# A change to a kernel

A Trainium2 kernel in Tile. Each change is traced through the code before it is run; then its result is given, and at the end why.

## The inputs

From the reference program:

~~~python
D_MODEL = 1024
BATCH = 1
SEQ = 2048
DEPTH = 2
N_MEM = 256
BLOCK_Q = 128
MIX_WIDTH = D_MODEL
MEM_WIDTH = D_MODEL // 4
MAIN_WIDTH = MIX_WIDTH - MEM_WIDTH
MEM_HEADS = 4
MEM_DIM = MEM_WIDTH // MEM_HEADS
MLA_V = 64
MLA_HEADS = MAIN_WIDTH // MLA_V
MLA_NOPE = 64
MLA_ROPE = 32
MLA_QK = MLA_NOPE + MLA_ROPE
Q_LORA = 384
KV_LORA = 256
ROPE_THETA = 10000.0
MAX_POS_OFFSET = 4096
FOX_DIM = 64
FOX_HEADS = MAIN_WIDTH // FOX_DIM
EPS = 1e-6
N_A = (DEPTH + 1) // 2
N_B = DEPTH // 2
A_IN = Q_LORA + KV_LORA + MLA_ROPE + MEM_WIDTH + MIX_WIDTH
B_IN = 3 * MAIN_WIDTH + FOX_HEADS + MEM_WIDTH + MIX_WIDTH
kernel_name = "hybrid_mla_fox_memory_trunk"
_drawn_inputs = setup_inputs
def setup_inputs(seed: int = 0) -> dict:
    key = jax.random.key(seed)
    ks = jax.random.split(key, 16)
    f32 = jnp.float32
    def nrm(k, shape, fan_in):
        return jax.random.normal(k, shape, f32) * (fan_in ** -0.5)
    def gain(k, shape):
        return 1.0 + 0.01 * jax.random.normal(k, shape, f32)
    x = jax.random.normal(ks[0], (BATCH, SEQ, D_MODEL), f32)
    mem = jax.random.normal(ks[1], (BATCH, N_MEM, D_MODEL), f32)
    positions = (jax.random.randint(ks[2], (BATCH, 1), 0, MAX_POS_OFFSET, dtype=jnp.int32)
                 + jnp.arange(SEQ, dtype=jnp.int32)[None, :])
    return {
        "x": x,
        "mem": mem,
        "positions": positions,
        "norm_pre": gain(ks[3], (DEPTH, D_MODEL)),
        "norm_post": gain(ks[4], (DEPTH, D_MODEL)),
        "mem_norm": gain(ks[5], (D_MODEL,)),
        "w_mem_kv": nrm(ks[6], (DEPTH, D_MODEL, 2 * MEM_WIDTH), D_MODEL),
        "w_out": nrm(ks[7], (DEPTH, MIX_WIDTH, D_MODEL), MIX_WIDTH),
        "w_in_a": nrm(ks[8], (N_A, D_MODEL, A_IN), D_MODEL),
        "q_norm_a": gain(ks[9], (N_A, Q_LORA)),
        "kv_norm_a": gain(ks[10], (N_A, KV_LORA)),
        "w_q_up_a": nrm(ks[11], (N_A, Q_LORA, MLA_HEADS * MLA_QK), Q_LORA),
        "w_kv_up_a": nrm(ks[12], (N_A, KV_LORA, MLA_HEADS * (MLA_NOPE + MLA_V)), KV_LORA),
        "w_in_b": nrm(ks[13], (N_B, D_MODEL, B_IN), D_MODEL),
        "b_f": jax.random.uniform(ks[14], (N_B, FOX_HEADS), f32, 1.0, 4.0),
    }
def setup_inputs(seed=0):
    import zlib
    import numpy as np
    out = dict(_drawn_inputs(seed))
    spreads = {}
    factors = {'norm_pre': 3.072,
     'norm_post': 5.169,
     'mem_norm': 6.571,
     'q_norm_a': 7.62,
     'kv_norm_a': 4.515}
    for name, (base, spread) in spreads.items():
        noise = np.random.default_rng([zlib.crc32(name.encode()), seed]).standard_normal(out[name].shape)
        drawn = base * np.exp(spread * noise) if base else spread * noise
        out[name] = __import__('jax').numpy.asarray(drawn.astype(out[name].dtype))
    for name, factor in factors.items():
        out[name] = (out[name] * factor).astype(out[name].dtype)
    return out
~~~

## The kernel

This version passes the check below. Parts that the changes do not touch are left out, as marked.

~~~python
import math
from contextlib import ExitStack
import numpy as np
import concourse.bass as bass
import concourse.bass_isa as bass_isa
import concourse.tile as tile
from concourse import mybir
from concourse._compat import with_exitstack
F32 = mybir.dt.float32
F32R = mybir.dt.float32r
F16 = mybir.dt.float16
BF16 = mybir.dt.bfloat16
I32 = mybir.dt.int32
AF = mybir.ActivationFunctionType
ALU = mybir.AluOpType
AX = mybir.AxisListType
PSUM = bass.MemoryType.PSUM
DRAM = bass.MemoryType.DRAM
P = 128
D = 1024
S = 2048
NT = S // P
KC = D // P
G = 512
NG = S // G
HEADS = 12
DH = 64
NOPE = 64
ROPE = 32
QK = NOPE + ROPE
QL = 384
KVL = 256
NMEM = 256
MEMW = 256
# ... lines 35 to 40 stand in the diff
B_Q, B_K, B_V, B_F, B_QM, B_GATE = 0, 768, 1536, 2304, 2316, 2572
class Trunk:
    def __init__(self, tc, ins, out):
        self.tc, self.nc, self.i, self.out = tc, tc.nc, ins, out
        self.alt = 0
    def hi(self, eng, out, in_, scale=1.0):
        nc = self.nc
        if eng == "act":
            nc.scalar.activation(out, in_, AF.Copy, scale=scale)
        elif eng == "dve":
            if isinstance(scale, float) and scale == 1.0:
                nc.vector.tensor_copy(out, in_)
            else:
                nc.vector.tensor_scalar(out, in_, scale, None, op0=ALU.mult)
        else:
            nc.gpsimd.tensor_scalar(out, in_, scale, 0.0, op0=ALU.mult, op1=ALU.add)
    def lo(self, eng, out, in_, hi, scale=1.0):
        nc = self.nc
        e = nc.vector if eng == "dve" else nc.gpsimd
        if hi.dtype == F32R:
            hi = hi.bitcast(F32)
        if isinstance(scale, float) and scale == 1.0:
            e.tensor_tensor(out=out, in0=in_, in1=hi, op=ALU.subtract)
        else:
            e.scalar_tensor_tensor(out=out, in0=in_, scalar=scale, in1=hi, op0=ALU.mult, op1=ALU.subtract)
    def evac(self, out, in_):
        self.alt ^= 1
        if self.alt:
            self.nc.scalar.activation(out, in_, AF.Copy)
        else:
            self.nc.vector.tensor_copy(out, in_)
    def rstd(self, pool, ssq, n, width, bufs=None):
        nc = self.nc
        v = pool.tile([P, width], F32, name="rs_v", tag="rs_v", bufs=bufs)
        s = pool.tile([P, width], F32, name="rs_s", tag="rs_s", bufs=bufs)
        r = pool.tile([P, width], F32, name="rs_r", tag="rs_r", bufs=bufs)
        t = pool.tile([P, width], F32, name="rs_t", tag="rs_t", bufs=bufs)
        o = pool.tile([P, width], F32, name="rs_o", tag="rs_o", bufs=bufs)
        nc.vector.tensor_scalar(v, ssq, 1.0 / n, EPS, op0=ALU.mult, op1=ALU.add)
        nc.scalar.activation(s, v, AF.Sqrt)
        nc.vector.reciprocal(r, s)
        nc.vector.tensor_tensor(out=t, in0=r, in1=r, op=ALU.mult)
        nc.vector.tensor_tensor(out=t, in0=t, in1=v, op=ALU.mult)
        nc.vector.tensor_scalar(t, t, -0.5, 1.5, op0=ALU.mult, op1=ALU.add)
        nc.vector.tensor_tensor(out=o, in0=r, in1=t, op=ALU.mult)
        return o
    def mm3(self, out, pairs, start=True, stop=True):
        nc = self.nc
        n = len(pairs)
        for i, (a, b) in enumerate(pairs):
            nc.tensor.matmul(out, lhsT=a, rhs=b, start=start and i == 0, stop=stop and i == n - 1)
    def constants(self, ctx):
        tc, nc, i = self.tc, self.nc, self.i
        cp = ctx.enter_context(tc.tile_pool(name="consts", bufs=1))
        self.cp = cp
        idf = cp.tile([P, P], F32, name="idf")
        nc.gpsimd.memset(idf, 0.0)
        nc.gpsimd.affine_select(out=idf, in_=idf, compare_op=ALU.not_equal, fill=1.0, base=0,
                                pattern=[[-1, P]], channel_multiplier=1)
        idr = cp.tile([P, P], F32R, name="idr")
        nc.vector.tensor_copy(idr, idf)
        idb = cp.tile([P, P], BF16, name="idb")
        nc.vector.tensor_copy(idb, idf)
        mqk = cp.tile([P, P], BF16, name="mqk")
        nc.gpsimd.memset(mqk, 0.0)
        nc.gpsimd.affine_select(out=mqk, in_=mqk, compare_op=ALU.is_ge, fill=NEG, base=0,
                                pattern=[[-1, P]], channel_multiplier=1)
        mkq = cp.tile([P, P], BF16, name="mkq")
        nc.gpsimd.memset(mkq, 0.0)
        nc.gpsimd.affine_select(out=mkq, in_=mkq, compare_op=ALU.is_ge, fill=NEG, base=0,
                                pattern=[[1, P]], channel_multiplier=-1)
        ones = cp.tile([P, P], F32, name="ones")
        nc.gpsimd.memset(ones, 1.0)
        self.idf, self.idr, self.idb, self.mqk, self.mkq, self.ones = idf, idr, idb, mqk, mkq, ones
        dp = ctx.enter_context(tc.tile_pool(name="scratch", bufs=1, space=DRAM))
# ... lines 116 to 125 left out
        self.fr = dp.tile([HEADS, 1 + 2 * NG, S], F32R, name="frd")
        self.vs = [dp.tile([S, HEADS * DH], F32, name=f"vs{l}") for l in range(2)]
        self.qms = [[dp.tile([P, S], F32, name=f"qms{l}_{c}") for c in range(2)] for l in range(2)]
        self.gs = [[dp.tile([P, S], F32, name=f"gs{l}_{c}") for c in range(KC)] for l in range(2)]
        self.kms = [[dp.tile([P, NMEM], F32, name=f"kms{l}_{c}") for c in range(2)] for l in range(2)]
# ... lines 131 to 134 left out
    def norm_t(self, pools, src, gain, hi_out, lo_out, sizes=D):
        nc = self.nc
        xp, sp, pp = pools
# ... lines 138 to 145 left out
        for half in range(2):
            pt = pp.tile([P, 4, P], F32, name="npt", tag="npt")
            for j in range(4):
                c = half * 4 + j
                nc.tensor.transpose(pt[:, j, :], xn[:, c * P:(c + 1) * P], self.idf)
            h = hi_out[:, half * 4:half * 4 + 4, :]
            self.hi("act", h, pt)
            self.lo("dve", lo_out[:, half * 4:half * 4 + 4, :], pt, h)
    def mem_kv(self):
        tc, nc, i = self.tc, self.nc, self.i
        with tc.tile_pool(name="mk", bufs=1) as mp, tc.tile_pool(name="mkx", bufs=2) as xp, \
             tc.tile_pool(name="mks", bufs=2) as sp, \
             tc.tile_pool(name="mkp", bufs=2, space=PSUM) as pp, \
             tc.tile_pool(name="mkp2", bufs=2, space=PSUM) as p2:
# ... lines 160 to 166 left out
            for l in range(2):
# ... lines 168 to 171 left out
                for c in range(KC):
                    self.hi("pool", wh[:, c, :], w[:, c, :])
                    self.lo("dve", wl[:, c, :], w[:, c, :], wh[:, c, :])
# ... lines 175 to 192 left out
    def rope_tables(self, tp, pp):
# ... lines 194 to 206 left out
        two_pi = 2.0 * math.pi
        parts, rest = [], two_pi
        for bits in (5, 13, 21):
            c = math.floor(rest * 2.0 ** bits) / 2.0 ** bits
            parts.append(c)
            rest -= c
        parts.append(float(np.float32(rest)))
        magic = 1.5 * 2.0 ** 23
        pi = float(np.nextafter(np.float32(math.pi), np.float32(0.0)))
        for g in range(NG):
# ... lines 217 to 222 left out
            for which, dst in (("cos", self.cos), ("sin", self.sin)):
# ... lines 224 to 232 left out
                if which == "cos":
                    nc.vector.tensor_scalar(r, r, math.pi / 2, None, op0=ALU.add)
# ... lines 235 to 238 left out
                else:
                    nc.scalar.activation(o, r, AF.Sin, scale=col[:, 1:2])
                nc.sync.dma_start(out=dst[:, sl], in_=o)
    def chunk_w(self, wp, wsrc, cols, eng_lo="pool"):
        nc = self.nc
        n = sum(b - a for a, b in cols)
        w = wp.tile([P, KC, P], F32, name="cw", tag="cw")
        off = 0
        for a, b in cols:
            nc.sync.dma_start(out=w[:, :, off:off + b - a], in_=wsrc[:, a:b].rearrange("(c p) n -> p c n", p=P))
            off += b - a
# ... lines 250 to 252 left out
        self.lo(eng_lo, wl[:, :, 0:n], w[:, :, 0:n], wh[:, :, 0:n])
        return wh, wl, n
    def proj_chunk(self, wp, stp, pp, wsrc, cols, hn, sink):
        wh, wl, n = self.chunk_w(wp, wsrc, cols)
        st = stp.tile([P, S], F32, name="pst", tag="pst")
        for g in range(NG):
# ... lines 259 to 271 left out
    def prologue(self, hp, src, l):
        tc, nc, i = self.tc, self.nc, self.i
        hn = []
        for g in range(NG):
            hh = hp.tile([P, KC, G], F32R, name=f"hh{g}")
            hl = hp.tile([P, KC, G], F32R, name=f"hl{g}")
            hn.append((hh, hl))
        with tc.tile_pool(name="prx", bufs=2) as xp, tc.tile_pool(name="prs", bufs=3) as sp, \
             tc.tile_pool(name="prp", bufs=3, space=PSUM) as pp, tc.tile_pool(name="prg", bufs=1) as gp:
# ... lines 281 to 287 left out
    def proj_a(self):
        tc, nc, i = self.tc, self.nc, self.i
        w = i["w_in_a"][0]
        with tc.tile_pool(name="hn", bufs=1) as hp:
            hn = self.prologue(hp, lambda t: i["x"][0, t * P:(t + 1) * P, :], 0)
            with tc.tile_pool(name="pw", bufs=2) as wp, tc.tile_pool(name="pst", bufs=2) as stp, \
                 tc.tile_pool(name="rt", bufs=1) as tp, \
                 tc.tile_pool(name="pp", bufs=6, space=PSUM) as pp:
# ... lines 296 to 318 left out
    def up_a(self):
        tc, nc, i = self.tc, self.nc, self.i
        with tc.tile_pool(name="uw", bufs=1) as up, tc.tile_pool(name="uwr", bufs=2) as rp, \
             tc.tile_pool(name="uc", bufs=2) as cpool, tc.tile_pool(name="us", bufs=2) as sp, \
             tc.tile_pool(name="ust", bufs=3) as stp, \
             tc.tile_pool(name="upp", bufs=5, space=PSUM) as pp, tc.tile_pool(name="ups", bufs=1, space=PSUM) as pss, \
             tc.tile_pool(name="upv", bufs=2, space=PSUM) as pv:
# ... lines 326 to 332 left out
            W = {}
            for nm, n, kc in (("qn", 768, 3), ("qr", 384, 3), ("qs", 384, 3), ("kn", 768, 2), ("kv", 768, 2)):
                W[nm] = [(up.tile([P, n], F32R, name=f"w{nm}h{c}"), up.tile([P, n], F32R, name=f"w{nm}l{c}"))
                         for c in range(kc)]
            hr = ROPE // 2
            for c in range(3):
                w = rp.tile([P, HEADS, QK], F32, name="uwq", tag="uw")
                nc.sync.dma_start(out=w.rearrange("p h d -> p (h d)"), in_=i["w_q_up_a"][0, c * P:(c + 1) * P, :])
                for nm, segs, d in (("qn", ((0, NOPE, 0),), NOPE), ("qr", ((NOPE, ROPE, 0),), ROPE),
                                    ("qs", ((NOPE + hr, hr, 0), (NOPE, hr, hr)), ROPE)):
                    h, lo = (x.rearrange("p (h d) -> p h d", d=d) for x in W[nm][c])
                    for a, n, o in segs:
                        self.hi("act", h[:, :, o:o + n], w[:, :, a:a + n])
                        self.lo("dve" if nm != "qs" else "pool", lo[:, :, o:o + n], w[:, :, a:a + n], h[:, :, o:o + n])
            for c in range(2):
                w = rp.tile([P, HEADS, NOPE + DH], F32, name="uwk", tag="uw")
                nc.sync.dma_start(out=w.rearrange("p h d -> p (h d)"), in_=i["w_kv_up_a"][0, c * P:(c + 1) * P, :])
                for nm, a in (("kn", 0), ("kv", NOPE)):
                    h, lo = (x.rearrange("p (h d) -> p h d", d=DH) for x in W[nm][c])
                    self.hi("pool", h, w[:, :, a:a + DH])
                    self.lo("dve", lo, w[:, :, a:a + DH], h)
            for g in range(NG):
# ... lines 355 to 360 left out
                for c in range(5):
                    self.hi("act", ch[:, c, :], c32[:, c, :], scale=gq[:, c:c + 1])
                    self.lo("dve", cl[:, c, :], c32[:, c, :], ch[:, c, :], scale=gq[:, c:c + 1])
                rs = []
                for nm, lo_c, hi_c, n in (("q", 0, 3, QL), ("k", 3, 5, KVL)):
                    acc = sp.tile([P, G], F32, name="uacc" + nm, tag="uacc" + nm, bufs=1)
                    nc.gpsimd.tensor_tensor(out=acc, in0=c32[:, lo_c, :], in1=c32[:, lo_c, :], op=ALU.mult)
                    for c in range(lo_c + 1, hi_c):
                        t = sp.tile([P, G], F32, name="usq", tag="usq")
                        nc.gpsimd.tensor_tensor(out=t, in0=c32[:, c, :], in1=c32[:, c, :], op=ALU.mult)
                        nc.gpsimd.tensor_tensor(out=acc, in0=acc, in1=t, op=ALU.add)
                    ps = pss.tile([P, G], F32, name="uss", tag="uss")
                    nc.tensor.matmul(ps, lhsT=self.ones, rhs=acc, start=True, stop=True)
                    v = self.rstd(sp, ps, n, G, bufs=1)
                    r = sp.tile([P, G], F32, name="ur" + nm, tag="ur" + nm)
                    nc.gpsimd.tensor_scalar(r, v, 1.0, 0.0, op0=ALU.mult, op1=ALU.add)
                    rs.append(r)
# ... lines 378 to 382 left out
                def up_mm(nm, m, lo_c):
                    ps = pp.tile([P, G], F32, name="upp", tag="upp")
                    prs = []
                    for c in range(len(W[nm])):
                        h, lo = W[nm][c]
                        ms = slice(m * P, (m + 1) * P)
                        prs += [(h[:, ms], ch[:, lo_c + c, :]), (h[:, ms], cl[:, lo_c + c, :]), (lo[:, ms], ch[:, lo_c + c, :])]
# ... lines 390 to 396 left out
                for m in range(3):
                    pr = up_mm("qr", m, 0)
# ... lines 399 to 411 left out
                for t in range(4):
# ... lines 413 to 418 left out
                    for n in range(2):
# ... lines 420 to 422 left out
                        for c in range(2):
                            h, lo = W["kv"][c]
                            prs += [(ch[:, 3 + c, tsl], h[:, ns]), (ch[:, 3 + c, tsl], lo[:, ns]), (cl[:, 3 + c, tsl], h[:, ns])]
                        self.mm3(ps, prs)
                        nc.scalar.activation(st[:, ns], ps, AF.Copy, scale=rt)
                    nc.sync.dma_start(out=self.vs[0][g * G + t * P:g * G + (t + 1) * P, :], in_=st)
    def proj_b(self):
# ... lines 430 to 432 left out
        with tc.tile_pool(name="hn", bufs=1) as hp, tc.tile_pool(name="fl", bufs=1) as fp:
            hn = self.prologue(hp, lambda t: self.h1[t], 1)
            fl = fp.tile([P, NT, HEADS], F32, name="flog")
            with tc.tile_pool(name="vw", bufs=2) as wp, tc.tile_pool(name="vst", bufs=3) as stp, \
                 tc.tile_pool(name="vpp", bufs=6, space=PSUM) as pp:
                for ch in range(3):
# ... lines 439 to 443 left out
                    for c in range(KC):
                        self.hi("pool", wh[:, c], wr[:, c])
                        self.lo("pool" if ch else "dve", wl[:, c], wr[:, c], wh[:, c])
# ... lines 447 to 453 left out
                        st = stp.tile([P, VW], F32, name="vst", tag="vst")
                        self.evac(st[:, 0:nv], ps[:, 0:nv])
                        nc.sync.dma_start(out=self.vs[1][t * P:(t + 1) * P, ch * VW:ch * VW + nv], in_=st[:, 0:nv])
                        if nv < VW:
                            nc.vector.tensor_copy(fl[:, t, :], ps[:, nv:VW])
            with tc.tile_pool(name="pw", bufs=2) as wp, tc.tile_pool(name="pst", bufs=2) as stp, \
                 tc.tile_pool(name="ft", bufs=1) as tp, tc.tile_pool(name="pp", bufs=5, space=PSUM) as pp, \
                 tc.tile_pool(name="fpp", bufs=2, space=PSUM) as fpp:
                for c in range(6):
                    self.proj_plain(wp, stp, pp, w, B_K + c * P, self.kbs[c], hn)
                    if c == 0:
                        self.forget(tp, fpp, fl)
                for c in range(6):
                    self.proj_plain(wp, stp, pp, w, B_Q + c * P, self.qbs[c], hn)
                for c in range(2):
                    self.proj_plain(wp, stp, pp, w, B_QM + c * P, self.qms[1][c], hn)
                for c in range(KC):
                    self.proj_gate(wp, stp, pp, w, B_GATE + c * P, self.gs[1][c], hn)
    def forget(self, tp, fpp, fl):
        nc, i = self.nc, self.i
        bf = tp.tile([P, HEADS], F32, name="fbf")
        self.bcast_row(bf, i["b_f"][0])
        nf = NT * HEADS
        z = tp.tile([P, NT, HEADS], F32, name="fz")
        nc.vector.tensor_tensor(out=z, in0=fl, in1=bf[:, None, :].to_broadcast([P, NT, HEADS]), op=ALU.add)
        a = tp.tile([P, NT, HEADS], F32, name="fa")
        nc.vector.tensor_scalar(a, z, -1.0, None, op0=ALU.mult)
        nc.vector.tensor_tensor(out=a, in0=a, in1=z, op=ALU.min)
        e = tp.tile([P, NT, HEADS], F32, name="fe")
        nc.scalar.activation(e, a, AF.Exp)
        nc.scalar.activation(e, e, AF.Ln, bias=1.0)
        nc.vector.tensor_scalar(z, z, 0.0, None, op0=ALU.min)
        lf = tp.tile([P, NT, HEADS], F32, name="flf")
        nc.vector.tensor_tensor(out=lf, in0=z, in1=e, op=ALU.subtract)
        cum = tp.tile([P, NT, HEADS], F32, name="fcum")
        nc.vector.memset(cum[:, 0, :], 0.0)
        for t in range(1, NT):
            nc.vector.tensor_tensor(out=cum[:, t, :], in0=cum[:, t - 1, :], in1=lf[:, t - 1, :], op=ALU.add)
        tri = tp.tile([P, P], F32, name="ftri")
        nc.gpsimd.memset(tri, 1.0)
        nc.gpsimd.affine_select(out=tri, in_=tri, compare_op=ALU.is_ge, fill=0.0, base=0,
                                pattern=[[1, P]], channel_multiplier=-1)
        F = tp.tile([HEADS, S], F32, name="fF")
        for g in range(NG):
            ps = fpp.tile([HEADS, G], F32, name="fps", tag="fps")
            for j in range(4):
                t = g * 4 + j
                o = ps[:, j * P:(j + 1) * P]
                nc.tensor.matmul(o, lhsT=lf[:, t, :], rhs=tri, start=True, stop=False)
                nc.tensor.matmul(o, lhsT=cum[:, t, :], rhs=self.ones, start=False, stop=True)
            nc.vector.tensor_copy(F[:, g * G:(g + 1) * G], ps)
        one = tp.tile([HEADS, G], F32R, name="fone")
        nc.vector.tensor_copy(one, self.ones[0:HEADS, 0:1].to_broadcast([HEADS, G]))
        for b in range(NG):
            sl = slice(b * G, (b + 1) * G)
            nc.gpsimd.dma_start(out=self.fr[:, 0, sl], in_=one)
            for g in range(NG):
                d = tp.tile([HEADS, G], F32, name="fd", tag="fd")
                nc.vector.tensor_scalar(d, F[:, sl], F[:, g * G:g * G + 1], -math.sqrt(DH), op0=ALU.subtract, op1=ALU.mult)
                dh = tp.tile([HEADS, G], F32R, name="fdh", tag="fdh", bufs=2)
                nc.vector.tensor_copy(dh, d)
                dl = tp.tile([HEADS, G], F32R, name="fdl", tag="fdl", bufs=2)
                self.lo("dve", dl, d, dh)
                nc.gpsimd.dma_start(out=self.fr[:, 1 + 2 * g, sl], in_=dh)
                nc.gpsimd.dma_start(out=self.fr[:, 2 + 2 * g, sl], in_=dl)
    def attention(self, l, y):
        tc, nc = self.tc, self.nc
        with ExitStack() as ctx:
            e = ctx.enter_context
            pools = dict(
                kr=e(tc.tile_pool(name="a_kr", bufs=1)), k=e(tc.tile_pool(name="a_k", bufs=2)),
# ... lines 525 to 531 stand in the diff
            self.ap = pools
            if l == 1:
                self.qm_t, self.qb_t = [], []
                ind = pools["c"].tile([1 + 2 * NG, NG, G], F32, name="ind")
                nc.gpsimd.memset(ind, 1.0)
                for g in range(NG):
                    for lo_b, hi_b in ((-(1 + 2 * g), 0), (0, 2 + 2 * g)):
                        cm = 1 if lo_b else -1
                        base = lo_b if lo_b else hi_b
                        nc.gpsimd.affine_select(out=ind[:, g, :], in_=ind[:, g, :], compare_op=ALU.is_ge, fill=0.0,
                                                base=base, pattern=[[0, G]], channel_multiplier=cm)
                for g in range(NG):
                    qm = pools["c"].tile([DH + 1 + 2 * NG, G], F32R, name=f"qm{g}")
                    qb = pools["c"].tile([DH + 1 + 2 * NG, G], F32R, name=f"qb{g}")
                    for t in (qm, qb):
                        nc.vector.tensor_copy(t[DH:DH + 1 + 2 * NG, :], ind[:, g, :])
                    self.qm_t.append(qm)
                    self.qb_t.append(qb)
            units = []
            for h in range(HEADS):
                st = {}
                for g in range(NG):
                    units.append(("mla" if l == 0 else "fox", h, g, st))
            for h in range(MEMH):
                st = {}
# ... lines 557 to 582 stand in the diff
        self.nk = {"mla": 4 * (g + 1), "fox": 4 * (g + 1), "mem": NMEM // P}[kind]
        self.scale = QK ** -0.5 if kind == "mla" else DH ** -0.5
        self.causal = kind != "mem"
    def load(self):
        K, nc, l, h, g, st = self.K, self.K.nc, self.l, self.h, self.g, self.st
        ap = K.ap
        sl = slice(g * G, (g + 1) * G)
        r = slice((h % 2) * DH, (h % 2) * DH + DH)
        if not st:
            self.load_head()
        if self.kind == "mla":
# ... lines 594 to 601 stand in the diff
            self.nmrow = qh[QK:QK + 1]
            self.passes = [((kh, QK + 1), (qh, QK + 1)), ((kl, QK), (qh, QK)), ((kh, QK), (ql, QK))]
            self.mx_ops = ((qh, QK), (kh, QK))
        else:
            src = K.qbs[h // 2] if self.kind == "fox" else K.qms[l][h // 2]
# ... lines 607 to 613 stand in the diff
                qb, qm = K.qb_t[g], K.qm_t[g]
                K.hi("pool", qm[0:DH], q[0:DH])
# ... lines 616 to 622 stand in the diff
            self.nmrow = qb[DH:DH + 1]
            self.passes = [((ka, P), (qa, P)), ((kb, nb), (qb, nb))]
    def load_head(self):
        K, nc, l, h, st = self.K, self.K.nc, self.l, self.h, self.st
        ap = K.ap
        r = slice((h % 2) * DH, (h % 2) * DH + DH)
        n = self.nk_all()
        if self.kind == "mla":
            kr = ap["kr"].tile([QK, S], F32, name="kraw", tag="kraw")
            nc.sync.dma_start(out=kr[0:NOPE], in_=K.ks[h // 2][r, :])
            nc.sync.dma_start(out=kr[NOPE:QK], in_=K.krs)
            kh = ap["k"].tile([QK + 1, S], F32R, name="kh", tag="kh")
            kl = ap["k"].tile([QK, S], F32R, name="kl", tag="kl")
            nc.vector.tensor_copy(kh[QK:QK + 1], K.ones[0:1, 0:1].to_broadcast([1, S]))
            for b in range(NG):
                sl = slice(b * G, (b + 1) * G)
                K.hi("pool", kh[0:QK, sl], kr[:, sl])
                K.lo("pool", kl[:, sl], kr[:, sl], kh[0:QK, sl])
            st["k"] = (kh, kl)
            vsrc = K.vs[l]
        else:
            w = n * P
            src = K.kbs[h // 2] if self.kind == "fox" else K.kms[l][h // 2]
            nb = DH + 1 + (2 * NG if self.kind == "fox" else 0)
            kr = ap["kr"].tile([P, w], F32, name="kraw", tag="kraw")
            nc.sync.dma_start(out=kr[0:DH], in_=src[r, :])
            nc.sync.dma_start(out=kr[DH:P], in_=src[r, :])
            ka = ap["k"].tile([P, w], F32R, name="kh", tag="kh")
            kb = ap["k"].tile([nb, w], F32R, name="kl", tag="kl")
            if self.kind == "fox":
                nc.gpsimd.dma_start(out=kb[DH:nb], in_=K.fr[h])
            else:
                nc.vector.tensor_copy(kb[DH:DH + 1], K.ones[0:1, 0:1].to_broadcast([1, w]))
            for b in range(max(1, w // G)):
                sl = slice(b * G, min((b + 1) * G, w))
                K.hi("pool", ka[:, sl], kr[:, sl])
                K.hi("dve", kb[0:DH, sl], kr[0:DH, sl])
                K.lo("pool", ka[DH:P, sl], kr[DH:P, sl], ka[DH:P, sl])
            st["k"] = (ka, kb)
            vsrc = K.vs[l] if self.kind == "fox" else K.vms[l]
        v = ap["v"].tile([P, n, DH], F32, name="vraw", tag="vraw")
        nc.sync.dma_start(out=v, in_=vsrc[:, h * DH:(h + 1) * DH].rearrange("(t p) d -> p t d", p=P))
        m = ap["s"].tile([P, 1], F32, name="vm", tag="vm")
        nc.vector.tensor_reduce(out=m, in_=v.rearrange("p t d -> p (t d)"), axis=AX.X, op=ALU.max, apply_absolute_value=True)
        ma = ap["s"].tile([P, 1], F32, name="vma", tag="vma")
        nc.gpsimd.partition_all_reduce(ma, m, channels=P, reduce_op=bass_isa.ReduceOp.max)
        nc.vector.tensor_scalar(ma, ma, 1.0e-30, None, op0=ALU.max)
        e = ap["s"].tile([P, 1], F32, name="ve", tag="ve")
        nc.vector.tensor_scalar(e.bitcast(I32), ma.bitcast(I32), 0x7F800000, None, op0=ALU.bitwise_and)
        sc = ap["s"].tile([P, 1], F32, name="vsc", tag="vsc")
        nc.vector.reciprocal(sc, e)
        nc.vector.tensor_scalar(sc, sc, 2.0 ** 14, None, op0=ALU.mult)
        iv = ap["s"].tile([P, 1], F32, name="viv", tag="viv")
        nc.vector.tensor_scalar(iv, e, 2.0 ** -14, None, op0=ALU.mult)
        vh = ap["v"].tile([P, n, DH + 2], F16, name="vh", tag="vh")
        vl = ap["v"].tile([P, n, DH], F16, name="vl", tag="vl")
        nc.gpsimd.memset(vh[:, :, DH:DH + 2], 1.0)
        K.hi("pool", vh[:, :, 0:DH], v, scale=sc)
        K.lo("dve", vl, v, vh[:, :, 0:DH], scale=sc)
        st["v"] = (vh, vl, iv)
    def nk_all(self):
        return NT if self.causal else NMEM // P
# ... lines 685 to 734 stand in the diff
                steps.append([(j, 0, 0, G, False), (j + 1, G, 0, G, False)])
            d = 4 * g
            steps.append([(d, 0, 0, G, True), (d + 1, G, P, G - P, True), (d + 3, 2 * G - P, 3 * P, P, True)])
            steps.append([(d + 2, 0, 2 * P, 2 * P, True)])
        else:
            steps.append([(0, 0, 0, G, False), (1, G, 0, G, False)])
# ... lines 741 to 778 stand in the diff
        vh, vl, _ = self.st["v"]
        if self.pv is None:
            self.pv = K.ap["pv"].tile([P, 4, DH + 1], F32, name="pv", tag="pv")
        for kt, off, q0, w, diag in blocks:
            for t in range(q0 // P, 4):
                o = off + t * P - q0
                for i, (p, v, n) in enumerate(((ph, vh, DH + 1), (ph, vl, DH), (pl, vh, DH + 1))):
                    nc.tensor.matmul(self.pv[:, t, 0:n], lhsT=p[:, o:o + P], rhs=v[:, kt, 0:n],
                                     start=self.first, stop=False, skip_group_check=True)
                    self.first = False
    def finish(self):
        K, nc, g, h = self.K, self.K.nc, self.g, self.h
        ap = K.ap
        iv = self.st["v"][2]
        r = ap["s"].tile([P, 4], F32, name="r4", tag="r4")
        nc.vector.reciprocal(r, self.pv[:, :, DH])
        col = (h if self.causal else HEADS + h) * DH
        nc.vector.scalar_tensor_tensor(out=self.y[:, 4 * g:4 * g + 4, col:col + DH], in0=self.pv[:, :, 0:DH], scalar=iv,
                                       in1=r[:, :, None].to_broadcast([P, 4, DH]), op0=ALU.mult, op1=ALU.mult)
def out_proj(K, l, y, resid, dst):
    tc, nc, i = K.tc, K.nc, K.i
    with tc.tile_pool(name="ow", bufs=1) as wp, tc.tile_pool(name="owr", bufs=2) as rp, \
         tc.tile_pool(name="ox", bufs=2) as xp, tc.tile_pool(name="os", bufs=3) as sp, \
         tc.tile_pool(name="opt", bufs=4, space=PSUM) as pt_, tc.tile_pool(name="opo", bufs=2, space=PSUM) as po:
        gain = wp.tile([P, D], F32, name="ogain")
        K.bcast_row(gain, i["norm_post"][l])
        W = []
        for c in range(KC):
            w = rp.tile([P, D], F32, name="ow", tag="ow")
            nc.sync.dma_start(out=w, in_=i["w_out"][l, c * P:(c + 1) * P, :])
            wh = wp.tile([P, D], F32R, name=f"owh{c}")
            wl = wp.tile([P, D], F32R, name=f"owl{c}")
            K.hi("act" if c % 2 else "dve", wh, w)
            K.lo("pool" if c % 2 else "dve", wl, w, wh)
            W.append((wh, wl))
        for t in range(NT):
            if t % 2 == 0:
                gt = xp.tile([P, KC, 2 * P], F32, name="ogt", tag="ogt")
                for c in range(KC):
                    nc.sync.dma_start(out=gt[:, c, :], in_=K.gs[l][c][:, t * P:(t + 2) * P])
            h = xp.tile([P, D], F32, name="oh", tag="oh")
            nc.sync.dma_start(out=h, in_=resid(t))
            zh = xp.tile([P, KC, P], F32R, name="ozh", tag="ozh")
            zl = xp.tile([P, KC, P], F32R, name="ozl", tag="ozl")
            for half in range(2):
                hs = slice(half * 4, half * 4 + 4)
                pt = pt_.tile([P, 4, P], F32, name="opt", tag="opt")
                for j in range(4):
                    c = half * 4 + j
                    nc.tensor.transpose(pt[:, j, :], y[:, t, c * P:(c + 1) * P], K.idf)
                z = xp.tile([P, 4, P], F32, name="oz", tag="oz")
                nc.vector.tensor_tensor(out=z, in0=pt, in1=gt[:, hs, (t % 2) * P:(t % 2) * P + P], op=ALU.mult)
                K.hi("act", zh[:, hs, :], z)
                K.lo("pool", zl[:, hs, :], z, zh[:, hs, :])
            ps = po.tile([P, D], F32, name="ops", tag="ops")
            for n in range(2):
                ns = slice(n * G, (n + 1) * G)
                K.mm3(ps[:, ns], [pr for c in range(KC) for pr in (
                    (zh[:, c, :], W[c][0][:, ns]), (zh[:, c, :], W[c][1][:, ns]), (zl[:, c, :], W[c][0][:, ns]))])
            sq = xp.tile([P, D], F32, name="osq", tag="osq", bufs=1)
            ssq = sp.tile([P, 1], F32, name="ossq", tag="ossq")
            nc.scalar.activation(sq, ps, AF.Square, accum_out=ssq)
            r = K.rstd(sp, ssq, D, 1)
            o = xp.tile([P, D], F32, name="oo", tag="oo")
            nc.vector.scalar_tensor_tensor(out=o, in0=ps, scalar=r, in1=gain, op0=ALU.mult, op1=ALU.mult)
            nc.vector.tensor_tensor(out=o, in0=o, in1=h, op=ALU.add)
            nc.sync.dma_start(out=dst(t), in_=o)
@with_exitstack
def trunk_kernel(ctx, tc, ins, out):
    K = Trunk(tc, ins, out)
# ... lines 849 to 852 left out
    with tc.tile_pool(name="ya", bufs=1) as yp:
# ... lines 854 to 857 left out
    with tc.tile_pool(name="yb", bufs=1) as yp:
# ... lines 859 to 877 left out
~~~

## The check

Each version is built for the chip and then run in the instruction-level simulator with its race detector on. The run must end, and the outputs must be finite and agree with the reference within bounds. A version can fail by a data race, a semaphore race, a deadlock, NaN or inf, wrong values, a read of memory that it has not written, or a refusal by the build. The simulator fills memory that was never written with NaN and refuses most reads of bytes that still belong to an earlier tile. Tile gives a tile its slot at its first write; tiles of one tag take their slots in the order in which the code first writes them, while other ready work may be reordered; a deadlock over slots is found when the kernel is built. The race detector takes semaphore waits and drains, with what follows from them, as order. Queue order serves between TensorE's matmuls and transposes, except in the row-tile case below; on another engine it does not order a compute instruction's write after an earlier compute instruction's read, whatever the distance. It also counts as data races, when nothing orders them, two engines on one PSUM bank and 32-partition quadrant, reads included; two matmuls from different row tiles of one tiling mode into one bank and quadrant; and two Pool instructions in which different Q7 cores both read or both write the same 16 partitions, the cores being counted from each operand's start partition. A wait on an engine's compute instruction covers its earlier compute instructions. Most reads of SBUF or PSUM bytes last written under another tensor's name are refused, padding included.

## Change 1, to the kernel above

~~~diff
--- before.py
+++ after.py
@@ -35,6 +35,8 @@
 MEMH = 4
 EPS = 1e-6
 THETA = 10000.0
+LEAD = 3.0
+LAG = 2
 LOGP = 8.0 * math.log(2.0)
 NEG = -1.0e30
 A_CQ, A_CKV, A_KR, A_QM, A_GATE = 0, 384, 640, 672, 928
@@ -525,7 +527,7 @@
                 q=e(tc.tile_pool(name="a_q", bufs=2)), v=e(tc.tile_pool(name="a_v", bufs=2)),
                 p=e(tc.tile_pool(name="a_p", bufs=3)), s=e(tc.tile_pool(name="a_s", bufs=3)),
                 c=e(tc.tile_pool(name="a_c", bufs=1)),
-                ps=e(tc.tile_pool(name="a_ps", bufs=2, space=PSUM)),
+                ps=e(tc.tile_pool(name="a_ps", bufs=4, space=PSUM)),
                 pm=e(tc.tile_pool(name="a_pm", bufs=2, space=PSUM)),
                 pv=e(tc.tile_pool(name="a_pv", bufs=2, space=PSUM)),
             )
@@ -557,26 +559,50 @@
                 for g in range(NG):
                     units.append(("mem", h, g, st))
             objs = [Unit(self, l, y, *u) for u in units]
-            n = len(objs)
-            objs[0].load()
-            objs[1].load()
-            for _ in objs[0].max_steps():
-                pass
-            objs[0].nm()
-            for u in range(n):
-                if u + 2 < n:
-                    objs[u + 2].load()
-                nxt = list(objs[u + 1].max_closures()) if u + 1 < n else []
-                steps = objs[u].main_closures()
-                k = 0
-                for si, s in enumerate(steps):
-                    want = math.ceil(len(nxt) * (si + 1) / len(steps))
-                    while k < want:
-                        nxt[k]()
-                        k += 1
-                    s()
-                if u + 1 < n:
-                    objs[u + 1].nm()
+            run_units(objs)
+def run_units(objs):
+    n = len(objs)
+    maxq = []
+    for u, o in enumerate(objs):
+        for f, c in o.max_closures():
+            maxq.append((u, f, c))
+        maxq.append((u, o.nm, 0.0))
+    start, t = [], 0.0
+    need = [0.0] * n
+    for u, f, c in maxq:
+        need[u] += c
+    acc, lead = 0.0, 0.0
+    for u, o in enumerate(objs):
+        start.append(t)
+        acc += need[u]
+        lead = max(lead, acc - t)
+        t += sum(c for _, c in o.main_closures())
+    lead += LEAD
+    loaded = 0
+    k = 0
+    done = 0.0
+    pend = []
+    def advance(target):
+        nonlocal k, done, loaded
+        while k < len(maxq) and done <= target:
+            u, f, c = maxq[k]
+            while loaded < min(n, u + 3):
+                objs[loaded].load()
+                loaded += 1
+            f()
+            done += c
+            k += 1
+    def flush(keep):
+        while len(pend) > keep:
+            pend.pop(0)()
+    t = 0.0
+    for u, o in enumerate(objs):
+        for f, c in o.main_closures():
+            advance(t + lead)
+            f(pend)
+            flush(LAG)
+            t += c
+    flush(0)
 class Unit:
     def __init__(self, K, l, y, kind, h, g, st):
         self.K, self.l, self.y, self.kind, self.h, self.g, self.st = K, l, y, kind, h, g, st
@@ -594,8 +620,8 @@
             q = ap["q"].tile([QK, G], F32, name="qraw", tag="qraw")
             nc.sync.dma_start(out=q[0:NOPE], in_=K.qs[h // 2][r, sl])
             nc.sync.dma_start(out=q[NOPE:QK], in_=K.qrs[h // 4][(h % 4) * ROPE:(h % 4 + 1) * ROPE, sl])
-            qh = ap["q"].tile([QK + 1, G], F32R, name="qh", tag="qh", bufs=3)
-            ql = ap["q"].tile([QK, G], F32R, name="ql", tag="ql", bufs=3)
+            qh = ap["q"].tile([QK + 1, G], F32R, name="qh", tag="qh", bufs=5)
+            ql = ap["q"].tile([QK, G], F32R, name="ql", tag="ql", bufs=5)
             K.hi("pool", qh[0:QK], q)
             K.lo("pool", ql, q, qh[0:QK])
             kh, kl = st["k"]
@@ -607,7 +633,7 @@
             q = ap["q"].tile([P, G], F32, name="qraw", tag="qraw")
             nc.sync.dma_start(out=q[0:DH], in_=src[r, sl])
             nc.sync.dma_start(out=q[DH:P], in_=src[r, sl])
-            qa = ap["q"].tile([P, G], F32R, name="qh", tag="qh", bufs=3)
+            qa = ap["q"].tile([P, G], F32R, name="qh", tag="qh", bufs=5)
             K.hi("pool", qa, q)
             ka, kb = st["k"]
             if self.kind == "fox":
@@ -616,7 +642,7 @@
                 nb = DH + 1 + 2 * NG
                 self.mx_ops = ((qm, nb), (kb, nb))
             else:
-                qb = ap["q"].tile([DH + 1, G], F32R, name="ql", tag="ql", bufs=3)
+                qb = ap["q"].tile([DH + 1, G], F32R, name="ql", tag="ql", bufs=5)
                 nb = DH + 1
                 self.mx_ops = ((qa, DH), (kb, DH))
             K.lo("pool", qb[0:DH], q[0:DH], qa[0:DH])
@@ -685,50 +711,42 @@
     def max_closures(self):
         K, nc, g = self.K, self.K.nc, self.g
         ap = K.ap
-        (q, qr), (k, kr) = self.mx_ops
-        self.mx = ap["s"].tile([P, 4, 2], F32, name="mx", tag="mx")
-        nchunk = (self.nk * P + 2 * G - 1) // (2 * G)
-        self.nchunk = nchunk
         out = []
         for t in range(4):
             nk = (4 * g + t + 1 if self.causal else self.nk) * P
-            def f(t=t, nk=nk):
-                for c in range((nk + 2 * G - 1) // (2 * G)):
-                    w = min(2 * G, nk - c * 2 * G)
-                    ps = ap["pm"].tile([P, 2 * G], F32, name="pm", tag="pm", bufs=1)
-                    for a in range(0, w, G):
-                        b = min(a + G, w)
-                        k0 = c * 2 * G + a
-                        diag = self.causal and k0 + b - a == nk
-                        nc.tensor.matmul(ps[:, a:b], lhsT=q[0:qr, t * P:(t + 1) * P], rhs=k[0:kr, k0:k0 + b - a],
-                                         start=True, stop=not diag)
-                        if diag:
-                            nc.tensor.matmul(ps[:, b - P:b], lhsT=K.idb, rhs=K.mqk, start=False, stop=True)
+            for c in range((nk + G - 1) // G):
+                def f(t=t, nk=nk, c=c):
+                    (q, qr), (k, kr) = self.mx_ops
+                    if t == 0 and c == 0:
+                        self.mx = ap["s"].tile([P, 4, NG], F32, name="mx", tag="mx", bufs=4)
+                        if self.causal and g:
+                            nc.gpsimd.memset(self.mx, -3.0e38)
+                    w = min(G, nk - c * G)
+                    diag = self.causal and c * G + w == nk
+                    ps = ap["pm"].tile([P, G], F32, name="pm", tag="pm")
+                    nc.tensor.matmul(ps[:, 0:w], lhsT=q[0:qr, t * P:(t + 1) * P], rhs=k[0:kr, c * G:c * G + w],
+                                     start=True, stop=not diag)
+                    if diag:
+                        nc.tensor.matmul(ps[:, w - P:w], lhsT=K.idb, rhs=K.mqk, start=False, stop=True)
                     nc.vector.tensor_reduce(out=self.mx[:, t, c:c + 1], in_=ps[:, 0:w], axis=AX.X, op=ALU.max)
-                if nchunk == 2 and nk <= 2 * G:
-                    nc.vector.tensor_copy(self.mx[:, t, 1:2], self.mx[:, t, 0:1])
-            out.append(f)
+                out.append((f, 0.065 + 0.00104 * min(G, nk - c * G)))
+        self.nchunk = g + 1 if self.causal else 1
         return out
-    def max_steps(self):
-        for f in self.max_closures():
-            yield f()
     def nm(self):
         K, nc = self.K, self.K.nc
         ap = K.ap
         nm = ap["s"].tile([P, 4], F32R, name="nm", tag="nm")
         m = self.mx[:, :, 0]
-        if self.nchunk == 2:
-            m2 = ap["s"].tile([P, 4], F32, name="mx2", tag="mx2")
-            nc.vector.tensor_tensor(out=m2, in0=m, in1=self.mx[:, :, 1], op=ALU.max)
-            m = m2
+        if self.nchunk > 1:
+            m = ap["s"].tile([P, 4], F32, name="mx2", tag="mx2")
+            nc.vector.tensor_reduce(out=m, in_=self.mx[:, :, 0:self.nchunk], axis=AX.X, op=ALU.max)
         nc.vector.tensor_scalar(nm, m, -1.0, LOGP / self.scale, op0=ALU.mult, op1=ALU.add)
-        ps = ap["pm"].tile([1, G], F32, name="pn", tag="pm", bufs=1)
+        ps = ap["pm"].tile([1, G], F32, name="pn", tag="pm")
         for t in range(4):
             nc.tensor.matmul(ps[:, t * P:(t + 1) * P], lhsT=nm[:, t:t + 1], rhs=K.idr, start=True, stop=True)
         nc.scalar.activation(self.nmrow, ps, AF.Copy)
     def main_closures(self):
         g = self.g
-        tiles = []
         steps = []
         if self.causal:
             for j in range(0, 4 * g, 2):
@@ -741,38 +759,40 @@
         self.pv = None
         self.first = True
         out = []
-        pend = []
-        def flush(keep):
-            while len(pend) > keep:
-                self.pv_step(*pend.pop(0))
-        for s in steps:
-            def f(s=s):
-                pend.append(self.s_step(s))
-                flush(1)
-            out.append(f)
-        def fin():
-            flush(0)
-            self.finish()
-        out.append(fin)
+        for j, s in enumerate(steps):
+            def f(pend, s=s, last=j == len(steps) - 1):
+                r = self.s_step(s)
+                def after():
+                    self.pv_step(*r)
+                    if last:
+                        self.finish()
+                pend.append(after)
+            out.append((f, 0.065 + 0.00104 * sum(b[3] for b in s)))
         return out
     def s_step(self, blocks):
         K, nc = self.K, self.K.nc
         ap = K.ap
-        ps = ap["ps"].tile([P, 2 * G], F32, name="ps", tag="ps")
-        for kt, off, q0, w, diag in blocks:
-            n = len(self.passes)
-            for i, ((k, kr), (q, qr)) in enumerate(self.passes):
-                nc.tensor.matmul(ps[:, off:off + w], lhsT=k[0:kr, kt * P:(kt + 1) * P], rhs=q[0:qr, q0:q0 + w],
-                                 start=i == 0, stop=i == n - 1 and not diag)
-            if diag:
-                nc.tensor.matmul(ps[:, off:off + P], lhsT=K.idb, rhs=K.mkq, start=False, stop=True)
+        pf = ap["p"].tile([P, 2 * G], F32, name="pf", tag="pf")
+        ph = ap["p"].tile([P, 2 * G], F16, name="ph", tag="ph", bufs=4)
+        pl = ap["p"].tile([P, 2 * G], F16, name="pl", tag="pl", bufs=4)
         w = max(b[1] + b[3] for b in blocks)
-        pf = ap["p"].tile([P, 2 * G], F32, name="pf", tag="pf")
-        nc.scalar.activation(pf[:, 0:w], ps[:, 0:w], AF.Exp, scale=self.scale)
-        ph = ap["p"].tile([P, 2 * G], F16, name="ph", tag="ph")
-        pl = ap["p"].tile([P, 2 * G], F16, name="pl", tag="pl")
+        for half in range(0, w, G):
+            ps = ap["ps"].tile([P, G], F32, name="ps", tag="ps")
+            for kt, off, q0, bw, diag in blocks:
+                if not half <= off < half + G:
+                    continue
+                o = off - half
+                n = len(self.passes)
+                for i, ((k, kr), (q, qr)) in enumerate(self.passes):
+                    nc.tensor.matmul(ps[:, o:o + bw], lhsT=k[0:kr, kt * P:(kt + 1) * P], rhs=q[0:qr, q0:q0 + bw],
+                                     start=i == 0, stop=i == n - 1 and not diag)
+                if diag:
+                    nc.tensor.matmul(ps[:, o:o + P], lhsT=K.idb, rhs=K.mkq, start=False, stop=True)
+            hw = min(G, w - half)
+            nc.scalar.activation(pf[:, half:half + hw], ps[:, 0:hw], AF.Exp, scale=self.scale)
         K.hi("act", ph[:, 0:w], pf[:, 0:w])
-        K.lo("dve", pl[:, 0:w], pf[:, 0:w], ph[:, 0:w])
+        K.cnt = getattr(K, "cnt", 0) + 1
+        K.lo("pool" if K.cnt % 4 == 0 else "dve", pl[:, 0:w], pf[:, 0:w], ph[:, 0:w])
         return blocks, ph, pl
     def pv_step(self, blocks, ph, pl):
         K, nc, g = self.K, self.K.nc, self.g
~~~

### Trace

1. The diff in order.
- `LEAD`, `LAG`: two constants.
- Pool `a_ps`: bufs 2 to 4; `ps` shrinks from `[P, 2 * G]` to `[P, G]`.
- `attention`: the per-unit loop becomes `run_units`, with a max queue, a computed `lead` and a deferred list `pend`.
- `load`: tags `qh` and `ql` go from 3 to 5 slots, in mla, fox and mem.
- `max_closures`: one closure per (t, 512-column chunk); `mx` is `[P, 4, NG]` with 4 slots; `pm` is one bank with 2 slots.
- `nm`: a reduce over `nchunk` columns.
- `main_closures`: takes `pend`, with `finish` inside the last deferred call.
- `s_step`: one PSUM tile per half; `ph` and `pl` get 4 slots; every fourth `lo` goes to Pool.

2. PSUM banks. `ps` takes 4 tiles of 2 KiB, `pm` takes 2, and `pv` is 4*65*4 = 1040 bytes, one bank, twice. That makes 8 of 8, and it fits.

3. SBUF, layer 1, per partition, in KiB: y 64, kraw 8, kh and kl 32, qraw 4, qh and ql 20, vraw 8, vh and vl about 8.2, pf 12, ph and pl 16, `ind` 8, qm and qb 16. The sum is about 196, plus about 3.25 for the printed constants and small `s` tiles. The usable size is about 208 KiB. Some constant lines are left out; nothing printed overflows.

4. Does a half of `s_step` lose sums through `start`? In the first diagonal step, blocks sit at offsets 0 (w 512), 512 (w 384) and 896 (w 128). Half 512 writes o=0..384, adds the mask at 0..128, then starts o=384..512. By the Trainium skill's PSUM page, a start clears the bank's bits and leaves the data. The first block has had its last accumulation by then, so its values stand. The last step has w = 256, and Exp reads 0:256, all written.

5. Does `nm` read an unwritten `mx` column? For g=3, nk runs 1664, 1792, 1920, 2048, so each t has 4 chunks and `nchunk` is 4. For g=0 only column 0 is read, and each t writes it. Mem has one chunk of 256. Every column read has a writer.

6. Pool `lo` on `pl`, `pf`, `ph`: all three are SBUF tiles and the op is a subtract, so no PSUM operand reaches GpSimd. The memset of `mx` is also SBUF, before the reduces of the same tile, which Tile orders.

7. Deferral: at most 3 entries sit in `pend` before `flush(LAG)`, against 4 `ph` slots. `pf` is released after `hi` and `lo`. `main_closures` is called twice per unit, but the first call only counts costs and both reset `pv` and `first` before any step runs. No slot is overdrawn here.

8. How far ahead does the max queue run? Max cost of a causal unit is 0.26(g+1) + 0.00104(2048g + 1280):
- g=0: 1.591
- g=1: 3.981
- g=2: 6.371
- g=3: 8.761
- head: 20.704

Main cost is (2g+1)*1.130 + 0.331: 1.461, 3.721, 5.981, 8.241, head 19.404. `lead = max(lead, acc - t)` at unit 3 is 20.704 - 11.163 = 9.541. Each later head adds 1.300, so head 11 gives 9.541 + 14.3 = 23.841. The mem units start from 15.6 and gain about 0.195 each, staying below. Adding `LEAD` gives 26.841.

9. First trip, u=0, `advance(0 + 26.841)`, before any main step. Done is 20.704 after unit 3, 22.296 after unit 4 and 26.277 after unit 5, still at or below 26.841. So unit 6's first max closure is entered, and `while loaded < min(n, u + 3)` loads up to index 8. Nine loads are traced before main of unit 0.

10. Layer 0, mla: `qh` has 5 slots. Unit 5's `qh` needs unit 0's slot, held until main 0 has read it. Is that a cycle? Main 0 reads its own `qh` and `ql`, head 0's `kh` and `kl`, and the row that `nm` 0 wrote. Its tags `ps`, `pf`, `ph`, `pl`, `pv` are not used by loads or max closures. Other ready work may be reordered, so main 0 can go ahead of load 5. Head 2's `kh` (load 8) likewise waits for mains 0 to 3, none of which needs load 8. No cycle appears in layer 0.

11. Layer 1, fox: the lines are `qb, qm = K.qb_t[g], K.qm_t[g]`, one persistent tile per g, and `K.lo("pool", qb[0:DH], q[0:DH], qa[0:DH])`. Units 0, 4 and 8 all have g=0 (heads 0, 1, 2), hence the same `qb0`. Main 0 reads it through `((kb, nb), (qb, nb))`, and in traced order it comes after the writes of loads 4 and 8. Taken alone, main 0 would multiply head 0's keys by head 2's residual of q, with row DH from `nm` 4: wrong values.

12. Can main 0 be reached at all in layer 1? Its read of `qb0` depends on load 8's `lo`. That `lo` reads `qa` of unit 8, tag `qh`, 5 slots. The `qa` tiles of units 0 to 4 fill them, and tiles of the tag are first written in order, so unit 5's `qa` needs a slot from one of these, and unit 8's needs four freed. Unit 0's `qa` is freed only after main 0 reads it via `((ka, P), (qa, P))`. Could another slot be freed first? Main 1 reads `qb1`, which load 5 rewrites from `qa` 5. Main 2 reads `qb2`, rewritten by load 6 from `qa` 6; main 3 reads `qb3`, rewritten by load 7 from `qa` 7. Main 4 reads `qb0`, rewritten by load 8. Each of the five holders therefore waits on a `qa` beyond the five slots. Unit 5's `qa` cannot get one.

13. Reordering does not help: the read of `qb0` after load 8's write is a true data dependence, and the slot wait closes the ring. The key slots add another: load 8 opens head 2, whose `kh` is third on a 2-slot tag and waits for mains 0 to 3.

14. Weighing. The PSUM halves, the `mx` columns and the new Pool operand close. The certain fault is the lookahead in layer 1: nine loads ahead of main 0 against five `qh` slots and four persistent `qb` tiles. The cycle holds on every schedule and would be met when the build allocates slots, before the wrong values of step 11 could appear. The forecast is a deadlock over slots.

Verdict before the run: it deadlocks (chance of passing: 4 in 100).

### Result

The version deadlocked.

~~~text
DeadlockException: Deadlock detected!
Tile kl_24322 (needed by I-24323, InstDMACopy from kernel.py::679) is waiting for a slot of tag 'kl' (without tag= or offset=, a tile's tag is its name) of pool 'a_k' (bufs=2); all of that tag's slots are held by kl_23946, kl_24076.
Tile vh_24350 (needed by I-24352, InstMemset from kernel.py::705) is waiting for a slot of tag 'vh' (without tag= or offset=, a tile's tag is its name) of pool 'a_v' (bufs=2); all of that tag's slots are held by vh_23974, vh_24104.
Tile ps_24415 (needed by I-24416, InstMatmult from kernel.py::787) is waiting for a slot of tag 'ps' (without tag= or offset=, a tile's tag is its name) of pool 'a_ps' (bufs=4); all of that tag's slots are held by ps_24370, ps_24375, ps_24398, ps_24411.
Tile qh_24171 (needed by I-24172, InstTensorScalarPtr from kernel.py::58) is waiting for a slot of tag 'qh' (without tag= or offset=, a tile's tag is its name) of pool 'a_q' (bufs=5); all of that tag's slots are held by qh_23982, qh_23989, qh_23996, qh_24028, qh_24112.
Tile qraw_24271 (needed by I-24272, InstDMACopy from kernel.py::634) is waiting for a slot of tag 'qraw' (without tag= or offset=, a tile's tag is its name) of pool 'a_q' (bufs=2); all of that tag's slots are held by qraw_24168, qraw_24239.
Tile kraw_25265 (needed by I-25266, InstDMACopy from kernel.py::674) is waiting for a slot of tag 'kraw' (without tag= or offset=, a tile's tag is its name) of pool 'a_kr' (bufs=1); all of that tag's slots are held by kraw_24318.
Tile vraw_26278 (needed by I-26279, InstDMACopy from kernel.py::690) is waiting for a slot of tag 'vraw' (without tag= or offset=, a tile's tag is its name) of pool 'a_v' (bufs=2); all of that tag's slots are held by vraw_24336, vraw_25283.
Tile kh_24321 (needed by I-24324, InstTensorScalarPtr from kernel.py::58) is waiting for a slot of tag 'kh' (without tag= or offset=, a tile's tag is its name) of pool 'a_k' (bufs=2); all of that tag's slots are held by kh_23945, kh_24075.
[cut]
~~~

## Trying a fix

Step 12 found this ring: qh_24171 is unit 5's, and the five holders qh_23982 to qh_24112 are units 0 to 4; kl_24322 and vh_24350 are head 2's, opened by load 8. The message is cut. Loads must stay below the traced main unit plus NG.

~~~diff
--- before.py
+++ after.py
@@ -583,9 +583,9 @@
     done = 0.0
     pend = []
-    def advance(target):
+    def advance(target, m):
         nonlocal k, done, loaded
-        while k < len(maxq) and done <= target:
+        while k < len(maxq) and done <= target and maxq[k][0] < m + NG:
             u, f, c = maxq[k]
-            while loaded < min(n, u + 3):
+            while loaded < min(n, u + 3, m + NG):
                 objs[loaded].load()
                 loaded += 1
@@ -599,5 +599,5 @@
     for u, o in enumerate(objs):
         for f, c in o.main_closures():
-            advance(t + lead)
+            advance(t + lead, u)
             f(pend)
             flush(LAG)
~~~

Before main m, loads reach at most m + 3: four distinct qb_t entries, at most four live qh tiles of five, and two heads against two key slots. Load m + 4 is traced after main m's last read, so step 11's wrong values go too. The computed lead still covers unit m's maxima. The new risk is a hidden fault in mem units, where deferred pv work outlives its main, or in the new Pool lo calls. Chance of passing: 86 in 100.

The patched version passed the check.

The run confirms that the build and the simulator accept the bounded lookahead; it was not run on a chip. The patch cures the fault and keeps the queue, the split banks and `LAG`. "Loads must stay below the traced main unit plus NG" holds for the four printed `qb` tiles. A second set in `self.qb_t` would not do by itself: load 8 was traced before main 0, and with two sets of four it would still rewrite the tile that main 0 reads. The bound also cuts into the computed lead: before main 0 the queue now stops after unit 3, at 20.704. It limits layer 0 and the mem units too, whose `q` tiles are their own, so there it is stricter than the shared `qb` tiles ask.

## Why change 1 failed

The deciding rule is that tiles of one tag are first written in code order, while a read must follow the write traced before it; together they close the ring. It comes from the statement of the check and from the code. Before the change, `objs[u + 2].load()` was the furthest load traced before main u, while `K.qb_t[g]` recurs at u + 4, so neither the three `qh` slots of that version nor the four shared tiles could be overrun.

On a chip. The build stops while the instructions are being ordered, so no program exists and nothing reaches a chip.

On a chip. The build stops while the instructions are being ordered, so no program exists and nothing reaches a chip.

The trace in hindsight. The forecast was right. Steps 9, 11 and 12 decided it. One step overstates: step 13 says that the key slots add another ring. Load 8's `lo` reads only `q` and `qa`, so no main from 0 to 3 needs head 2's `kh`; its wait follows from the ring and closes none. The recount gives the same 9.541, 23.841 and 26.841; unit 6's first closure brings the total to about 26.87 and stops the loop. The message names fox tiles where it can be read, so step 10's clearance of layer 0 is likely but not shown by it, and the patched version bounds the lookahead there as well. Step 11's wrong values were not run. Step 3 rested partly on left-out lines, among them constants and the shape of `y`; no space refusal came, and the patched version, which changes no tile, passed. That pass also bears out steps 4 to 7 on the PSUM halves, the `mx` columns, the Pool operand and the deferred calls.

To carry over. When a change lets loads be traced further ahead of their consumers, compute the greatest lookahead in units. Compare it with every rotating tag's slots and with the distance at which each persistent, reused tile is rewritten. More loads than slots is not by itself a deadlock: it becomes one where the reader that would free a slot waits for one of the later loads. A persistent tile rewritten before its reader is traced gives wrong values even where slots suffice.
